# A change to a kernel

A Trainium2 kernel in raw Bass. Each change is traced through the code before it is run; then its result is given, and at the end why.

## The inputs

From the reference program:

~~~python
D_MODEL = 2048
BATCH = 1
SEQ = 512
DEPTH = 1
N_MIXERS = 4
D_FF = 4 * D_MODEL
EPS = 1e-6
NEG = -1e30
FORCE = 1e30
CONV_WIDTH = 31
NSA_HEADS = 16
NSA_HEAD_DIM = D_MODEL // NSA_HEADS
NSA_KV_GROUPS = 4
NSA_HPG = NSA_HEADS // NSA_KV_GROUPS
CMP_BLOCK = 32
CMP_STRIDE = 16
SEL_BLOCK = 64
SEL_TOPK = 16
WINDOW = 512
NSA_Q_CHUNK = 32
POOL_WINDOWS = (2, 4, 8, 16)
POOL_GROUPS = len(POOL_WINDOWS)
POOL_GROUP_DIM = D_MODEL // POOL_GROUPS
MLA_HEADS = 16
MLA_NOPE_DIM = 128
MLA_ROPE_DIM = 64
MLA_V_DIM = 128
MLA_Q_RANK = 512
MLA_KV_RANK = 256
ROPE_THETA = 10000.0
MLA_Q_CHUNK = 128
N_USES = tuple((DEPTH - m + N_MIXERS - 1) // N_MIXERS for m in range(N_MIXERS))
kernel_name = "hybrid_conv_nsa_pool_mla_trunk"
~~~

The reference program's inputs, by name, type and shape:

~~~text
x: float32 [1, 512, 2048]
c: float32 [1, 2048]
ada_w: float32 [1, 2048, 12288]
ada_b: float32 [1, 12288]
norm1_g: float32 [1, 2048]
norm2_g: float32 [1, 2048]
mlp_w1: float32 [1, 2048, 8192]
mlp_w2: float32 [1, 8192, 2048]
final_g: float32 [2048]
conv_w_in: float32 [1, 2048, 4096]
conv_b_in: float32 [1, 4096]
conv_w_dw: float32 [1, 31, 2048]
conv_b_dw: float32 [1, 2048]
conv_ln_g: float32 [1, 2048]
conv_ln_b: float32 [1, 2048]
conv_w_out: float32 [1, 2048, 2048]
conv_b_out: float32 [1, 2048]
nsa_w_q: float32 [0, 2048, 2048]
nsa_w_kv_cmp: float32 [0, 2048, 1024]
nsa_w_kv_slc: float32 [0, 2048, 1024]
nsa_w_kv_win: float32 [0, 2048, 1024]
nsa_cmp_pe: float32 [0, 2, 32, 128]
nsa_cmp_w1: float32 [0, 2, 32, 128, 128]
nsa_cmp_w2: float32 [0, 2, 128, 128]
nsa_w_gate: float32 [0, 2048, 48]
nsa_b_gate: float32 [0, 48]
nsa_w_o: float32 [0, 2048, 2048]
pool_w: float32 [0, 4, 512, 512]
pool_b: float32 [0, 2048]
pool_scale: float32 [0, 2048]
mla_w_dq: float32 [0, 2048, 512]
mla_q_norm_g: float32 [0, 512]
mla_w_uq: float32 [0, 512, 3072]
mla_w_dkv: float32 [0, 2048, 320]
mla_kv_norm_g: float32 [0, 256]
mla_w_uk: float32 [0, 256, 2048]
mla_w_uv: float32 [0, 256, 2048]
mla_w_o: float32 [0, 2048, 2048]
~~~

## The kernel

This version passes the check below. Parts that the changes do not touch are left out, as marked.

~~~python
from contextlib import ExitStack
import numpy as np
import concourse.bass as bass
from concourse import mybir
F32 = mybir.dt.float32
F32R = mybir.dt.float32r
ALU = mybir.AluOpType
ACT = mybir.ActivationFunctionType
ET = mybir.EngineType
P = 128
D = 2048
T = 512
KC = D // P
FF = 4 * D
BLK = 8
NBLK = FF // P // BLK
TAPS = 31
EPS = 1e-6
TILES = 16
U = TILES * P
RAW = 4
# ... lines 22 to 31 stand in the diff
COL, _n = {}, 0
for _name, _w in PARAMS:
    COL[_name] = _n
    _n += _w
NPAR = _n
def trunk_kernel(nc, xT, c, w, ada, par, out):
    x_d = xT.rearrange("(k p) t -> p k t", p=P)
    out_d = out.rearrange("(k p) t -> p k t", p=P)
    with ExitStack() as ctx:
        def sb(name, shape, dt=F32, scope=ctx):
            return scope.enter_context(nc.sbuf_tensor(name, shape, dt))
        def sem(name):
            return ctx.enter_context(nc.semaphore(name))
        xb = sb("xb", [P, KC * T])
        hhi = sb("hhi", [P, KC * T], F32R)
        hlo = sb("hlo", [P, KC * T], F32R)
        raw = sb("raw", [P, RAW, U])
        whi = sb("whi", [P, WS, U], F32R)
        wlo = sb("wlo", [P, WS, U], F32R)
        pr = sb("pr", [P, NPAR])
        mod = sb("mod", [P, ADA])
        modb = sb("modb", [P, ADA])
        b1p = sb("b1p", [P, 2 * KC])
        g1b = sb("g1b", [P, KC])
        rstd = sb("rstd", [P, T])
        ta = sb("ta", [P, T])
# ... lines 58 to 75 stand in the diff
            return buf[:, bass.ds(k * T + lo, n)]
        def col(name, k, n=1):
            return pr[:, bass.ds(COL[name] + k, n)]
        x_in = [sem(f"x_in{i}") for i in range(4)]
        xr_in = [sem(f"xr_in{i}") for i in range(4)]
        c_in, par_in = sem("c_in"), sem("par_in")
# ... lines 82 to 88 stand in the diff
        unit_done = sem("unit_done")
        ada_mul = sem("ada_mul")
        ada_used = sem("ada_used")
        small = sem("small")
        xsq_done = sem("xsq_done")
# ... lines 94 to 100 stand in the diff
        hhi_done = sem("hhi_done")
        hlo_done = sem("hlo_done")
        sig_done = sem("sig_done")
        glu_done = sem("glu_done")
        conv_done = sem("conv_done")
        csq_done = sem("csq_done")
        s1_done = sem("s1_done")
        s2_done = sem("s2_done")
        yg_done = sem("yg_done")
        x1_done = sem("x1_done")
        x1sq_done = sem("x1sq_done")
        ss1_done = sem("ss1_done")
        relu_done = sem("relu_done")
        dsq_done = sem("dsq_done")
        dhi_done = sem("dhi_done")
        dlo_done = sem("dlo_done")
# ... lines 117 to 126 stand in the diff
            eng.wait_ge(ada_in[a % 2], 16 * (a // 2 + 1) + 8 * off)
        @block.sync
        def _(sp):
            sp.dma_start(csb[:], c.partition_broadcast(P)).then_inc(c_in, 16)
            sp.dma_start(pr[:], par).then_inc(par_in, 16)
            for i in range(4):
                sp.dma_start(xb[:, 4 * i * T:4 * (i + 1) * T].rearrange("p (k t) -> p k t", t=T),
                             x_d[:, 4 * i:4 * i + 4, :]).then_inc(x_in[i], 16)
            def load_unit(q, off=0):
                if q >= RAW:
                    sp.wait_ge(wlo_done, q - RAW + 1 + off)
                sp.dma_start(raw[:, q % RAW:q % RAW + 1, :], w[:, bass.ds(q + off, 1), :]
                             ).then_inc(raw_in[q % RAW], 16)
            def load_ada(a, off=0):
                if a >= 2:
                    sp.wait_ge(ada_used, a - 1 + off)
                sp.dma_start(adar[:, a % 2:a % 2 + 1, :], ada[:, bass.ds(a + off, 1), :]
                             ).then_inc(ada_in[a % 2], 16)
            a = 0
            for q in range(A0, A1):
                for _ in range(4):
                    load_ada(a)
                    a += 1
                load_unit(q)
# ... lines 151 to 197 stand in the diff
                t = slice(tile * P, (tile + 1) * P)
                out = ps[:, bank, :]
                pe.matmul(out, whi[:, slot, t], xhi, start=first, stop=False, skip_group_check=True)
                pe.matmul(out, whi[:, slot, t], xlo, start=False, stop=False, skip_group_check=True)
                return pe.matmul(out, wlo[:, slot, t], xhi, start=False, stop=last, skip_group_check=True)
            def outer_unit(q, s, h0, i=None):
                i, first = (0, s == 0) if i is None else (i, False)
                pe.wait_ge(wlo_done, 2 * i + (q + s + 1))
                for kk in range(2):
                    k = 4 * i + (2 * s + kk)
                    pe.wait_ge(hlo_done, k + (h0 + 1))
                    for o in range(8):
                        last = product(o, s, 8 * kk + o, ch(hhi, k), ch(hlo, k), first and kk == 0, False)
                last.then_inc(unit_done, 1)
            def outer_units(q, h0):
                for s in range(2):
                    outer_unit(q, s, h0)
                with loop(ET.PE, 1, 4) as i:
                    for s in range(2):
                        outer_unit(q, s, h0, i)
            def inner_unit(slot, bank, seen):
                pe.wait_ge(wlo_done, seen)
# ... lines 220 to 230 stand in the diff
                for s in range(2):
                    pe.wait_ge(glu_done, 2 * i + (3 + s))
# ... lines 233 to 241 stand in the diff
                inner_unit(s, s, B1 + s + 1)
            with loop(ET.PE, 1, 4) as i:
                for s in range(2):
# ... lines 245 to 251 stand in the diff
                for nn in range(2):
                    for k in range(BLK):
                        if wait_hidden is not None and nn == 0:
                            pe.wait_ge(dlo_done, wait_hidden + (k + 1))
                        last = product(4 + 2 * (m % 2) + nn, m % 2, 8 * nn + k, ch(dhi, k), ch(dlo, k),
                                       k == 0, k == BLK - 1)
                last.then_inc(unit_done, 1)
            def w2_block(b):
                pe.wait_ge(x2_done, 16 * b + 1)
                pe.wait_ge(relu_done, 8 * b + 6)
                w2_unit(0, 16 * b + (W2_0 + 1), 8 * b)
                w2_unit(1, 16 * b + (W2_0 + 2))
                with loop(ET.PE, 1, 4) as i:
                    for s in range(2):
                        pe.wait_ge(x2_done, 16 * b + 4 * i + (2 * s - 1))
                        w2_unit(s, 16 * b + 2 * i + (W2_0 + s + 1))
            with loop(ET.PE, 0, NBLK - 1) as b:
                w2_block(b)
                with loop(ET.PE, 0, 4) as i:
                    for s in range(2):
                        pe.wait_ge(relu_done, 8 * b + 2 * i + (BLK + s - 1))
# ... lines 273 to 279 stand in the diff
                wait_raw(act, q, off)
# ... lines 281 to 304 stand in the diff
                act.activation(sig[:], ps[:, bank, :], ACT.Sigmoid, bias=col("b_in", c + KC)).then_inc(sig_done, 1)
            def c_square(c):
                act.wait_ge(conv_done, c + 2)
                act.wait_ge(s2_done, c + 1)
                act.activation(sq[:], ch(xb, c), ACT.Square).then_inc(csq_done, 1)
            split_hi(8)
            act.wait_ge(unit_done, A1)
            for c in range(4):
                sigmoid(c, 2 * c + 1, c)
                if c == 0:
                    split_hi(9)
            def ada_sum(a, off):
                act.wait_ge(ada_mul, a - 2 * KC + 1 + off)
                act.activation(adar[:, a % 2, :], adar[:, a % 2, :], ACT.Copy,
                               accum_out=mod[:, bass.ds(a + off, 1)]).then_inc(ada_used, 1)
            with loop(ET.Activation, 0, 6) as i:
                for s in range(2):
                    split_hi(A1 + 2 + 2 * s, 4 * i)
# ... lines 323 to 346 stand in the diff
                    act.wait_ge(x1_done, n)
                act.activation(sig[:], ps[:, bank, :], ACT.Identity, scale=modb[:, M_G1 + n:M_G1 + n + 1],
                               bias=g1b[:, n:n + 1]).then_inc(yg_done, 1)
            def x1_square(n):
                act.wait_ge(x1_done, n + 1)
                if n:
                    act.wait_ge(ss1_done, n)
                act.activation(sq[:], ch(xb, n), ACT.Square).then_inc(x1sq_done, 1)
            act.wait_ge(small, SMALL_G1)
            act.wait_ge(unit_done, B1)
            gated(0, 0)
            gated(1, 1)
            split_hi(B1 + 1)
            for n in range(2, 8):
                gated(n, n)
                x1_square(n - 2)
# ... lines 363 to 413 stand in the diff
            def chain(ins):
                steps[0] += 1
# ... lines 416 to 431 stand in the diff
                s = adar[:, a % 2, :]
                dve.scalar_tensor_tensor(s, s, 1.0, csb[:], ALU.mult, ALU.mult,
                                         accum_out=mod[:, bass.ds(a + off, 1)]).then_inc(ada_used, 1)
            def lo_part(k, n, src):
                dve.wait_ge(hhi_done, n + 1)
                dve.tensor_tensor(ch(hlo, k), src[:], f(ch(hhi, k)), ALU.subtract).then_inc(hlo_done, 1)
# ... lines 438 to 456 stand in the diff
                                  ALU.mult, ALU.add).then_inc(hf_ready, 1)
            a0_chunk(0)
            with loop(ET.DVE, 1, KC) as k:
                a0_chunk(k)
            lo_part(KC - 1, KC - 1, tb)
            steps[0] += KC
            n_small = 2 + 2 * KC
            def glu(c, bank):
                dve.wait_ge(sig_done, c + 1)
                dve.scalar_tensor_tensor(ch(xb, c), ps[:, bank, :], col("b_in", c), sig[:], ALU.add, ALU.mult
                                         ).then_inc(glu_done, 1)
            def conv(c, bank, n0):
                acc0 = ps[:, bank, :]
                def tap(j):
                    return col("w_dw", c * TAPS + j)
# ... lines 472 to 488 stand in the diff
                for s in range(2):
                    conv(2 * i + s, 4 + s, 2 * TAPS * i + (steps[0] + TAPS * s))
                    glu(2 * i + (4 + s), 2 * s)
            steps[0] += 12 * TAPS
            for c in range(12, KC):
# ... lines 494 to 569 stand in the diff
            dve.tensor_tensor(modb[:, M_SH2:M_SH2 + KC], mod[:, M_SH2:M_SH2 + KC], col("ada_b", M_SH2, KC), ALU.add
                              ).then_inc(small, 1)
            dve.wait_ge(small, SMALL_G1 + 2)
# ... lines 573 to 604 stand in the diff
            dve.wait_ge(ada_used, ADA)
            dve.tensor_tensor(modb[:, M_G2:M_G2 + KC], mod[:, M_G2:M_G2 + KC], col("ada_b", M_G2, KC), ALU.add
# ... lines 607 to 623 stand in the diff
                    if m == 0:
                        dve.wait_ge(x2_done, 16 * b + 1)
                    x2(m)
                    split_lo(W2_0 + m + 2, 16 * b)
                for j in range(BLK):
                    hidden_lo(BLK + j, 8 * b)
                    split_lo(W2_0 + BLK + j + 2, 16 * b)
            q = W2_0 + 16 * (NBLK - 1)
            for m in range(BLK):
                dve.wait_ge(unit_done, q + m + 1)
                if m == 0:
                    dve.wait_ge(x2_done, 16 * (NBLK - 1) + 1)
# ... lines 636 to 649 stand in the diff
                pool.wait_ge(whi_done, q + 1 + off)
                pool.tensor_tensor(wlo[:, q % WS, :], raw[:, q % RAW, :], f(whi[:, q % WS, :]), ALU.subtract
                                   ).then_inc(wlo_done, 1)
            def c_sums(c):
                pool.wait_ge(conv_done, c + 2)
                pool.wait_ge(s1_done, c + 1)
                pool.tensor_tensor(s1[:], s1[:], ch(xb, c), ALU.add).then_inc(s1_done, 1)
# ... lines 657 to 662 stand in the diff
                split_lo(q)
            pool.wait_ge(ada_used, 2 * KC)
            pool.wait_ge(cs_ready, 1)
            with loop(ET.Pool, 0, 6) as i:
# ... lines 667 to 679 stand in the diff
def _units(w_in, w_out, w1, w2):
    every = list(range(KC))
    in_cols = [h * KC + c for c in range(4) for h in range(2)]
    for j in range(8):
        yield _tiles(w_in, [2 * j, 2 * j + 1], in_cols)
    for c in range(4, KC):
# ... lines 686 to 691 left out
    for b in range(NBLK):
        for j in range(BLK):
            if b == 0:
                yield _tiles(w1, [2 * j, 2 * j + 1], list(range(8)))
            else:
                yield _tiles(w1, every, [BLK * b + j])
        rows = list(range(BLK * b, BLK * (b + 1)))
        for m in range(BLK):
            yield np.concatenate([_tiles(w2, rows, [2 * m + nn]) for nn in range(2)], axis=1)
def kernel(x, c, ada_w, ada_b, norm1_g, norm2_g, mlp_w1, mlp_w2, final_g, conv_w_in, conv_b_in, conv_w_dw,
# ... lines 702 to 704 left out
    def chunks(v):
        return np.asarray(v).reshape(-1, P).T
# ... lines 707 to 710 left out
    ada = np.ascontiguousarray(np.asarray(ada_w)[0].T.reshape(ADA, P, D)[order])
    dw = np.asarray(conv_w_dw)[0].T.reshape(KC, P, TAPS).transpose(1, 0, 2).reshape(P, -1)
    packed = {"ada_b": chunks(np.asarray(ada_b)[0])[:, order], "norm1_g": chunks(norm1_g), "norm2_g": chunks(norm2_g),
              "final_g": chunks(final_g), "b_in": chunks(conv_b_in), "b_dw": chunks(conv_b_dw),
              "ln_g": chunks(conv_ln_g), "ln_b": chunks(conv_ln_b), "b_out": chunks(conv_b_out), "w_dw": dw}
    arrays = {
        "xT": np.ascontiguousarray(np.asarray(x)[0].T),
# ... lines 718 to 720 left out
        "par": np.ascontiguousarray(np.concatenate([packed[name] for name, _ in PARAMS], axis=1)),
# ... lines 722 to 724 left out
    out = nc.dram_tensor("out", (D, T), F32, kind="ExternalOutput").ap()
# ... lines 726 to 728 left out
    return np.ascontiguousarray(r.results[0]["out"].T).reshape(1, T, D)
~~~

## The check

Each version is built for the chip and then run in the instruction-level simulator with its race detector on. The run must end, and the outputs must be finite and agree with the reference within bounds. A version can fail by a data race, a semaphore race, a deadlock, NaN or inf, wrong values, a read of memory that it has not written, or a refusal by the build. The simulator fills memory that was never written with NaN and refuses most reads of bytes that still belong to an earlier tile. The race detector takes semaphore waits and drains, with what follows from them, as order. Queue order serves between TensorE's matmuls and transposes, except in the row-tile case below; on another engine it does not order a compute instruction's write after an earlier compute instruction's read, whatever the distance. It also counts as data races, when nothing orders them, two engines on one PSUM bank and 32-partition quadrant, reads included; two matmuls from different row tiles of one tiling mode into one bank and quadrant; and two Pool instructions in which different Q7 cores both read or both write the same 16 partitions, the cores being counted from each operand's start partition. A wait on an engine's compute instruction covers its earlier compute instructions. Most reads of SBUF or PSUM bytes last written under another tensor's name are refused, padding included.

## Change 1, to the kernel above

~~~diff
--- before.py
+++ after.py
@@ -22,10 +22,11 @@
 WS = 2
 A0, A1, B0, B1, C0, W2_0 = 0, 8, 32, 40, 48, 56
 NUNITS = C0 + 2 * BLK * NBLK
-LO_POOL = B0 + 2
+LO_POOL = W2_0 + 2
 M_G1, M_SC2, M_SH2, M_G2 = 2 * KC, 3 * KC, 4 * KC, 5 * KC
 ADA = 6 * KC
-ADA_A1, ADA_B0, ADA_B1, ADA_C0 = 24, 12, 16, 12
+ADA_A1, ADA_B0, ADA_B1, ADA_C0 = 12, 18, 18, 16
+FIN_POOL = 11
 SMALL_G1 = 2 * KC + 4
 PARAMS = [("ada_b", ADA), ("norm1_g", KC), ("norm2_g", KC), ("final_g", KC), ("b_in", 2 * KC), ("b_dw", KC),
           ("ln_g", KC), ("ln_b", KC), ("b_out", KC), ("w_dw", KC * TAPS)]
@@ -58,18 +59,23 @@
         tb = sb("tb", [P, T])
         sq = sb("sq", [P, T])
         ssum = sb("ssum", [P, T])
-        ones = sb("ones", [P, P])
+        st = sb("st", [P, 16])
+        ones = sb("ones", [P, 1])
+        ident = sb("ident", [P, P])
+        dump = sb("dump", [P, 1])
         with ExitStack() as early:
             csb = sb("csb", [P, D], scope=early)
             adar = sb("adar", [P, 2, D], scope=early)
             sig = sb("sig", [P, T], scope=early)
-            acc1 = sb("acc1", [P, T], scope=early)
+            pacc = sb("pacc", [P, T], scope=early)
             s1 = sb("s1", [P, T], scope=early)
             s2 = sb("s2", [P, T], scope=early)
         dhi = sb("dhi", [P, BLK * T], F32R)
         dlo = sb("dlo", [P, BLK * T], F32R)
         ps = ctx.enter_context(nc.psum_tensor("ps", [P, 8, T], F32))
         mu = ssum
+        scaled, normed, silus = (ta, s1), (tb, s2), (sq, pacc)
+        relus, squares = (ta, tb), (sq, ssum)
         def f(ap):
             return ap.bitcast(F32)
         def ch(buf, k, lo=0, n=T):
@@ -82,7 +88,7 @@
         raw_in = [sem(f"raw_in{i}") for i in range(RAW)]
         ada_in = [sem(f"ada_in{i}") for i in range(2)]
         out_done = sem("out_done")
-        ones_set = sem("ones_set")
+        ones_set, ident_clear, ident_set = sem("ones_set"), sem("ident_clear"), sem("ident_set")
         cs_ready = sem("cs_ready")
         whi_done = sem("whi_done")
         wlo_done = sem("wlo_done")
@@ -94,7 +100,10 @@
         xsq_used = sem("xsq_used")
         stat_done = sem("stat_done")
         var_done = sem("var_done")
+        root_done = sem("root_done")
+        spread_done = sem("spread_done")
         rstd_done = sem("rstd_done")
+        warm = sem("warm")
         dv = sem("dv")
         ac = sem("ac")
         hf_ready = sem("hf_ready")
@@ -117,10 +126,14 @@
         x2_done = sem("x2_done")
         x2sq_done = sem("x2sq_done")
         ss2_done = sem("ss2_done")
-        fin_done = sem("fin_done")
+        fg_done = sem("fg_done")
+        fin_dve = sem("fin_dve")
+        fin_pool = sem("fin_pool")
         block = ctx.enter_context(nc.Block())
         def loop(eng, n0, n1):
             return nc.Fori(n0, n1, engines=(eng,))
+        def ada_share(n, j):
+            return (j + 1) * n // 8 - j * n // 8
         def wait_raw(eng, q, off=0):
             eng.wait_ge(raw_in[q % RAW], 16 * (q // RAW + 1) + (16 // RAW) * off)
         def wait_ada(eng, a, off=0):
@@ -151,47 +164,39 @@
             load_unit(A1)
             load_unit(A1 + 1)
             with loop(ET.SP, 0, 6) as i:
-                for s in (0, 2):
-                    load_unit(A1 + 2 + s, 4 * i)
-                    load_unit(A1 + 3 + s, 4 * i)
-                    load_ada(2 * KC + s, 4 * i)
-                    load_ada(2 * KC + s + 1, 4 * i)
+                for s in range(2):
+                    load_unit(A1 + 2 + 2 * s, 4 * i)
+                    load_unit(A1 + 3 + 2 * s, 4 * i)
+                    load_ada(2 * KC + s, 2 * i)
             a += ADA_A1
-            for j in range(8):
-                load_unit(B0 + 2 + j)
-                for _ in range(3 if j % 2 else 0):
-                    load_ada(a)
-                    a += 1
-                if j % 2 == 0 and j:
-                    g = j // 2 - 1
-                    sp.wait_ge(hf_ready, KC + 4 * g + 4)
-                    sp.dma_start(xb[:, 4 * g * T:4 * (g + 1) * T].rearrange("p (k t) -> p k t", t=T),
-                                 x_d[:, 4 * g:4 * g + 4, :]).then_inc(xr_in[g], 16)
-            g = 3
-            sp.wait_ge(hf_ready, KC + 4 * g + 4)
-            sp.dma_start(xb[:, 4 * g * T:4 * (g + 1) * T].rearrange("p (k t) -> p k t", t=T),
-                         x_d[:, 4 * g:4 * g + 4, :]).then_inc(xr_in[g], 16)
-            for j in range(8):
-                load_unit(B1 + 2 + j)
-                for _ in range(2):
-                    load_ada(a)
-                    a += 1
-            for j in range(8):
-                load_unit(C0 + 2 + j)
-                for _ in range(2 if j < 6 else 0):
-                    load_ada(a)
-                    a += 1
+            def x_again(g):
+                sp.wait_ge(hf_ready, KC + 4 * g + 4)
+                sp.dma_start(xb[:, 4 * g * T:4 * (g + 1) * T].rearrange("p (k t) -> p k t", t=T),
+                             x_d[:, 4 * g:4 * g + 4, :]).then_inc(xr_in[g], 16)
+            for q0, n_ada in ((B0, ADA_B0), (B1, ADA_B1), (C0, ADA_C0)):
+                for j in range(8):
+                    load_unit(q0 + 2 + j)
+                    for _ in range(ada_share(n_ada, j)):
+                        load_ada(a)
+                        a += 1
+                    if q0 == B0 and j % 2 and j > 1:
+                        x_again(j // 2 - 1)
+                if q0 == B0:
+                    x_again(3)
             assert a == ADA
             load_unit(W2_0 + 2)
             load_unit(W2_0 + 3)
             with loop(ET.SP, 1, (NUNITS - W2_0) // RAW) as i:
                 for q in range(RAW):
                     load_unit(W2_0 + q, 4 * i)
-            for n in range(0, KC, 2):
-                sp.wait_ge(fin_done, n + 2)
-                sp.dma_start(out_d[:, n:n + 2, :], xb[:, n * T:(n + 2) * T].rearrange("p (k t) -> p k t", t=T)
+            stores = [(fin_dve, n, min(2, FIN_POOL - n)) for n in range(0, FIN_POOL, 2)]
+            for i, n in enumerate(range(FIN_POOL, KC)):
+                stores.insert(2 * i + 1, (fin_pool, n, 1))
+            for done, n, m in stores:
+                sp.wait_ge(done, n + m - (FIN_POOL if done is fin_pool else 0))
+                sp.dma_start(out_d[:, n:n + m, :], xb[:, n * T:(n + m) * T].rearrange("p (k t) -> p k t", t=T)
                              ).then_inc(out_done, 16)
-            sp.wait_ge(out_done, 16 * (KC // 2))
+            sp.wait_ge(out_done, 16 * len(stores))
         @block.tensor
         def _(pe):
             def product(bank, slot, tile, xhi, xlo, first, last):
@@ -220,11 +225,23 @@
                 for k in range(KC):
                     last = product(bank, slot, k, ch(hhi, k), ch(hlo, k), k == 0, k == KC - 1)
                 last.then_inc(unit_done, 1)
+            def token_sums(bank, col0, src, start):
+                for j in range(T // P):
+                    last = pe.matmul(ps[:, bank, col0 + j:col0 + j + 1], src[:, j * P:(j + 1) * P], ones[:],
+                                     start=start and j == 0, stop=False, skip_group_check=True)
+                return last
+            def spread(bank, col0):
+                for j in range(T // P):
+                    last = pe.matmul(ps[:, bank, j * P:(j + 1) * P], st[:, col0 + j:col0 + j + 1].to_broadcast([P, P]),
+                                     ident[:], start=j == 0, stop=False, skip_group_check=True)
+                last.then_inc(spread_done, 1)
             pe.wait_ge(ones_set, 1)
             for k in range(KC):
                 pe.wait_ge(xsq_done, k + 1)
-                s = pe.matmul(ps[:, 7, :], ones[:], (sq if k % 2 else sig)[:], start=k == 0, stop=k == KC - 1)
-                s.then_inc(xsq_used, 1)
+                token_sums(6, 0, sq if k % 2 else sig, k == 0).then_inc(xsq_used, 1)
+            pe.wait_ge(ident_set, 1)
+            pe.wait_ge(root_done, 1)
+            spread(7, 8)
             pe.wait_ge(rstd_done, 1)
             outer_units(A0, 0)
             with loop(ET.PE, 0, 6) as i:
@@ -233,9 +250,12 @@
                     inner_unit(0, 2 * s, 4 * i + (A1 + 2 * s + 1))
                     inner_unit(1, 2 * s + 1, 4 * i + (A1 + 2 * s + 2))
             pe.wait_ge(s1_done, KC + 1)
-            pe.matmul(ps[:, 6, :], ones[:], s1[:], start=True, stop=True).then_inc(stat_done, 1)
+            token_sums(0, 0, s1, True)
             pe.wait_ge(s2_done, KC + 1)
-            pe.matmul(ps[:, 7, :], ones[:], s2[:], start=True, stop=True).then_inc(stat_done, 1)
+            token_sums(0, 4, s2, False).then_inc(stat_done, 1)
+            pe.wait_ge(root_done, 2)
+            spread(1, 8)
+            spread(2, 12)
             outer_units(B0, KC)
             for s in range(2):
                 pe.wait_ge(yg_done, s + 1)
@@ -245,7 +265,9 @@
                     pe.wait_ge(yg_done, 2 * i + (7 + s))
                     inner_unit(s, s, 2 * i + (B1 + s + 1))
             pe.wait_ge(ss1_done, KC)
-            pe.matmul(ps[:, 2, :], ones[:], ssum[:], start=True, stop=True).then_inc(stat_done, 1)
+            token_sums(2, 0, ssum, True).then_inc(stat_done, 1)
+            pe.wait_ge(root_done, 3)
+            spread(3, 8)
             outer_units(C0, 2 * KC)
             def w2_unit(m, seen, wait_hidden=None):
                 pe.wait_ge(wlo_done, seen)
@@ -273,7 +295,9 @@
                         inner_unit(s, s, 16 * b + 2 * i + (W2_0 + BLK + s + 1))
             w2_block(NBLK - 1)
             pe.wait_ge(ss2_done, KC)
-            pe.matmul(ps[:, 2, :], ones[:], ssum[:], start=True, stop=True).then_inc(stat_done, 1)
+            token_sums(0, 0, ssum, True).then_inc(stat_done, 1)
+            pe.wait_ge(root_done, 4)
+            spread(1, 8)
         @block.scalar
         def _(act):
             def split_hi(q, off=0):
@@ -281,24 +305,36 @@
                 if q >= WS:
                     act.wait_ge(unit_done, q - WS + 1 + off)
                 act.activation(whi[:, q % WS, :], raw[:, q % RAW, :], ACT.Copy).then_inc(whi_done, 1)
-            def root(n):
+            def preload(func):
+                act.wait_ge(ones_set, 1)
+                act.activation(dump[:], ones[:], func).then_inc(warm, 1)
+            def root(n, bank, mean_bank=None):
                 act.wait_ge(var_done, n)
-                act.activation(rstd[:], ta[:], ACT.Sqrt).then_inc(rstd_done, 1)
-            def h_hi(k, n):
+                act.activation(st[:, 8:12], st[:, 4:8], ACT.Sqrt).then_inc(root_done, 1)
+                if mean_bank is not None:
+                    preload(ACT.Silu)
+                act.wait_ge(spread_done, n + (n > 2))
+                act.activation(rstd[:], ps[:, bank, :], ACT.Copy).then_inc(rstd_done, 1)
+                if mean_bank is not None:
+                    act.wait_ge(spread_done, n + 1)
+                    act.activation(mu[:], ps[:, mean_bank, :], ACT.Copy).then_inc(rstd_done, 1)
+            def h_hi(k, n, src):
                 act.wait_ge(hf_ready, n + 1)
-                act.activation(ch(hhi, k), tb[:], ACT.Copy).then_inc(hhi_done, 1)
+                act.activation(ch(hhi, k), src[:], ACT.Copy).then_inc(hhi_done, 1)
             act.wait_ge(c_in, 16)
             act.activation(csb[:], csb[:], ACT.Silu).then_inc(cs_ready, 1)
+            preload(ACT.Sqrt)
             for k in range(KC):
                 act.wait_ge(x_in[k // 4], 16)
                 if k >= 2:
                     act.wait_ge(xsq_used, k - 1)
                 act.activation((sq if k % 2 else sig)[:], ch(xb, k), ACT.Square).then_inc(xsq_done, 1)
-            root(1)
+            root(1, 7)
+            preload(ACT.Sigmoid)
             for j in range(8):
-                h_hi(2 * j, 2 * j)
+                h_hi(2 * j, 2 * j, tb)
                 split_hi(j)
-                h_hi(2 * j + 1, 2 * j + 1)
+                h_hi(2 * j + 1, 2 * j + 1, tb)
             act.wait_ge(par_in, 16)
             def sigmoid(c, bank, n):
                 act.wait_ge(glu_done, n)
@@ -323,24 +359,28 @@
                     split_hi(A1 + 3 + 2 * s, 4 * i)
                     act.wait_ge(unit_done, 4 * i + (A1 + 2 * s + 2))
                     sigmoid(2 * i + (4 + s), 2 * s + 1, 2 * i + (4 + s))
-                    ada_sum(2 * KC + 2 * s, 4 * i)
-                    ada_sum(2 * KC + 2 * s + 1, 4 * i)
+                    ada_sum(2 * KC + s, 2 * i)
                     c_square(2 * i + s)
+            preload(ACT.Sqrt)
             for c in range(12, KC):
                 c_square(c)
-            root(2)
+            root(2, 1, 2)
             def z(k):
-                act.wait_ge(hf_ready, KC + k + 1)
-                act.wait_ge(hlo_done, KC + k)
-                act.activation(sq[:], tb[:], ACT.Silu, scale=col("ln_g", k), bias=col("ln_b", k)).then_inc(ac, 1)
-                act.wait_ge(ac, k + 1)
-                act.activation(ch(hhi, k), sq[:], ACT.Copy).then_inc(hhi_done, 1)
+                if k < KC:
+                    act.wait_ge(hf_ready, KC + k + 1)
+                    if k >= 2:
+                        act.wait_ge(hlo_done, KC + k - 1)
+                    act.activation(silus[k % 2][:], normed[k % 2][:], ACT.Silu, scale=col("ln_g", k),
+                                   bias=col("ln_b", k)).then_inc(ac, 1)
+                if k:
+                    act.wait_ge(ac, k)
+                    act.activation(ch(hhi, k - 1), silus[(k - 1) % 2][:], ACT.Copy).then_inc(hhi_done, 1)
             for k in range(4):
                 z(k)
             for j in range(7):
                 split_hi(B0 + 2 + j)
-                for k in (4 + 2 * j, 5 + 2 * j):
-                    if k < KC:
+                for k in range(4 * j + 4, 4 * j + 8):
+                    if k <= KC:
                         z(k)
             def gated(n, bank):
                 if n:
@@ -363,51 +403,62 @@
             x1_square(6)
             for j in range(8):
                 n = 8 + j
+                if j == 7:
+                    preload(ACT.Sqrt)
                 act.wait_ge(unit_done, B1 + j + 1)
                 gated(n, j % 2)
                 split_hi(B1 + j + 2)
                 x1_square(n - 1)
             x1_square(15)
-            root(3)
+            root(3, 3)
             for k in range(4):
-                h_hi(k, 2 * KC + k)
+                h_hi(k, 2 * KC + k, normed[k % 2])
             for j in range(7):
                 split_hi(C0 + 2 + j)
-                for k in (4 + 2 * j, 5 + 2 * j):
+                for k in range(4 * j + 4, 4 * j + 8):
                     if k < KC:
-                        h_hi(k, 2 * KC + k)
+                        h_hi(k, 2 * KC + k, normed[k % 2])
             def hidden(j, bank, off=0):
                 n = j + off
-                if j:
-                    act.wait_ge(dlo_done, n)
-                act.activation(ta[:], ps[:, bank, :], ACT.Relu).then_inc(relu_done, 1)
+                if j >= 2:
+                    act.wait_ge(dlo_done, n - 1)
+                act.activation(relus[j % 2][:], ps[:, bank, :], ACT.Relu).then_inc(relu_done, 1)
                 act.wait_ge(relu_done, n + 1)
-                act.activation(sq[:], ta[:], ACT.Square).then_inc(dsq_done, 1)
-                act.wait_ge(dsq_done, n + 1)
-                act.activation(ch(dhi, j % BLK), sq[:], ACT.Copy).then_inc(dhi_done, 1)
+                act.activation(squares[j % 2][:], relus[j % 2][:], ACT.Square).then_inc(dsq_done, 1)
+            def hidden_hi(j, off=0):
+                act.wait_ge(dsq_done, j + 1 + off)
+                act.activation(ch(dhi, j % BLK), squares[j % 2][:], ACT.Copy).then_inc(dhi_done, 1)
             act.wait_ge(ada_used, ADA)
             act.wait_ge(unit_done, W2_0)
-            hidden(0, 0)
-            split_hi(W2_0 + 1)
-            for j in range(1, BLK):
+            for j in range(BLK):
                 hidden(j, j)
+                if j:
+                    hidden_hi(j - 1)
+                if j == 3:
+                    split_hi(W2_0 + 1)
+            hidden_hi(BLK - 1)
             with loop(ET.Activation, 0, NBLK - 1) as b:
                 for m in range(BLK):
                     split_hi(W2_0 + m + 2, 16 * b)
                 for j in range(BLK):
                     act.wait_ge(unit_done, 16 * b + (W2_0 + BLK + j + 1))
                     hidden(BLK + j, j % 2, 8 * b)
+                    hidden_hi(BLK + j, 8 * b)
                     split_hi(W2_0 + BLK + j + 2, 16 * b)
             q = W2_0 + 16 * (NBLK - 1)
             for m in range(BLK):
                 if m < BLK - 2:
                     split_hi(q + m + 2)
+                if m == BLK - 2:
+                    preload(ACT.Sqrt)
                 for n in (2 * m, 2 * m + 1):
                     act.wait_ge(x2_done, 16 * (NBLK - 1) + n + 2)
-                    if n:
-                        act.wait_ge(ss2_done, n)
-                    act.activation(sq[:], ch(xb, n), ACT.Square).then_inc(x2sq_done, 1)
-            root(4)
+                    if n >= 2:
+                        act.wait_ge(ss2_done, n - 1)
+                    act.activation((ta if n % 2 else sq)[:], ch(xb, n), ACT.Square).then_inc(x2sq_done, 1)
+                    act.wait_ge(x2sq_done, n + 1)
+                    act.activation(ch(xb, n), ch(xb, n), ACT.Copy, scale=col("final_g", n)).then_inc(fg_done, 1)
+            root(4, 1)
         @block.vector
         def _(dve):
             steps = [0]
@@ -416,16 +467,16 @@
                 ins.then_inc(dv, 1)
                 dve.wait_ge(dv, steps[0])
             dve.memset(ones[:], 1.0).then_inc(ones_set, 1)
-            dve.memset(acc1[:, 0:1], 0.0).then_inc(conv_done, 1)
+            dve.memset(pacc[:, 0:1], 0.0).then_inc(conv_done, 1)
             dve.wait_ge(par_in, 16)
             dve.tensor_scalar(b1p[:, 0:KC], pr[:, COL["ada_b"]:COL["ada_b"] + 2 * KC:2], 1.0, None, ALU.add
                               ).then_inc(small, 1)
             dve.tensor_scalar(b1p[:, KC:2 * KC], col("ada_b", M_SC2, KC), 1.0, None, ALU.add).then_inc(small, 1)
             def variance(bank):
-                chain(dve.tensor_scalar(tb[:], ps[:, bank, :], 1.0 / D, EPS, ALU.mult, ALU.add))
-                dve.reciprocal(ta[:], tb[:]).then_inc(var_done, 1)
+                chain(dve.tensor_scalar(st[:, 0:4], ps[:, bank, 0:4], 1.0 / D, EPS, ALU.mult, ALU.add))
+                dve.reciprocal(st[:, 4:8], st[:, 0:4]).then_inc(var_done, 1)
             dve.wait_ge(xsq_used, KC)
-            variance(7)
+            variance(6)
             dve.wait_ge(cs_ready, 1)
             def ada_reduce(a, off=0):
                 wait_ada(dve, a, off)
@@ -438,19 +489,24 @@
             def a0_chunk(k):
                 first = isinstance(k, int)
                 ada_reduce(0, 2 * k)
-                if not first:
-                    lo_part(k - 1, k - 1, tb)
-                ada_reduce(1, 2 * k)
                 if first:
                     dve.wait_ge(rstd_done, 1)
+                else:
+                    dve.wait_ge(hf_ready, k)
                 dve.tensor_tensor(ta[:], ch(xb, k), rstd[:], ALU.mult).then_inc(dv, 1)
-                dve.wait_ge(ada_used, 2 * k + 2)
+                ada_reduce(1, 2 * k)
+                dve.wait_ge(ada_used, 2 * k + 1)
                 dve.wait_ge(small, 2 * k + 2)
                 dve.scalar_tensor_tensor(modb[:, bass.ds(2 * k, 1)], mod[:, bass.ds(2 * k, 1)],
                                          b1p[:, bass.ds(k, 1)], col("norm1_g", k), ALU.add, ALU.mult
                                          ).then_inc(small, 1)
+                if not first:
+                    lo_part(k - 1, k - 1, tb)
+                dve.wait_ge(ada_used, 2 * k + 2)
                 dve.tensor_tensor(modb[:, bass.ds(2 * k + 1, 1)], mod[:, bass.ds(2 * k + 1, 1)],
                                   col("ada_b", 2 * k + 1), ALU.add).then_inc(small, 1)
+                if not first:
+                    dve.wait_ge(hlo_done, k)
                 dve.wait_ge(small, 2 * k + 4)
                 dve.wait_ge(dv, k + (steps[0] + 1))
                 dve.tensor_scalar(tb[:], ta[:], modb[:, bass.ds(2 * k, 1)], modb[:, bass.ds(2 * k + 1, 1)],
@@ -472,17 +528,17 @@
                 dve.wait_ge(glu_done, c + 1)
                 dve.tensor_scalar(acc0, ch(xb, c), tap(30), col("b_dw", c), ALU.mult, ALU.add).then_inc(dv, 1)
                 dve.wait_ge(conv_done, c + 1)
-                dve.tensor_scalar(acc1[:, 1:T], ch(xb, c, 0, T - 1), tap(29), None, ALU.mult).then_inc(dv, 1)
+                dve.tensor_scalar(pacc[:, 1:T], ch(xb, c, 0, T - 1), tap(29), None, ALU.mult).then_inc(dv, 1)
                 n = 2
                 for j in range(28, -1, -1):
                     s = TAPS - 1 - j
-                    acc = acc1[:, s:T] if j % 2 else acc0[:, s:T]
+                    acc = pacc[:, s:T] if j % 2 else acc0[:, s:T]
                     dve.wait_ge(dv, n0 + (n - 1))
                     dve.scalar_tensor_tensor(acc, ch(xb, c, 0, T - s), tap(j), acc, ALU.mult, ALU.add
                                              ).then_inc(dv, 1)
                     n += 1
                 dve.wait_ge(dv, n0 + n)
-                dve.tensor_tensor(ch(xb, c), acc0, acc1[:], ALU.add).then_inc(conv_done, 1)
+                dve.tensor_tensor(ch(xb, c), acc0, pacc[:], ALU.add).then_inc(conv_done, 1)
             for c in range(4):
                 glu(c, 2 * c)
             with loop(ET.DVE, 0, 6) as i:
@@ -494,76 +550,66 @@
                 conv(c, 4 + c % 2, steps[0])
                 steps[0] += TAPS
             dve.wait_ge(stat_done, 1)
-            chain(dve.tensor_scalar(mu[:], ps[:, 6, :], 1.0 / D, None, ALU.mult))
-            chain(dve.tensor_tensor(ta[:], mu[:], mu[:], ALU.mult))
-            dve.wait_ge(stat_done, 2)
-            chain(dve.scalar_tensor_tensor(tb[:], ps[:, 7, :], 1.0 / D, ta[:], ALU.mult, ALU.subtract))
-            chain(dve.tensor_scalar(tb[:], tb[:], 0.0, EPS, ALU.max, ALU.add))
-            dve.reciprocal(ta[:], tb[:]).then_inc(var_done, 1)
-            dve.wait_ge(ada_used, 2 * KC + ADA_A1)
+            chain(dve.tensor_scalar(st[:, 12:16], ps[:, 0, 0:4], 1.0 / D, None, ALU.mult))
+            chain(dve.tensor_tensor(st[:, 0:4], st[:, 12:16], st[:, 12:16], ALU.mult))
+            chain(dve.scalar_tensor_tensor(st[:, 0:4], ps[:, 0, 4:8], 1.0 / D, st[:, 0:4], ALU.mult, ALU.subtract))
+            chain(dve.tensor_scalar(st[:, 0:4], st[:, 0:4], 0.0, EPS, ALU.max, ALU.add))
+            dve.reciprocal(st[:, 4:8], st[:, 0:4]).then_inc(var_done, 1)
+            def z(k):
+                if k < KC:
+                    if k >= 2:
+                        dve.wait_ge(hf_ready, KC + k - 1)
+                    dve.tensor_tensor(scaled[k % 2][:], ch(xb, k), mu[:], ALU.subtract).then_inc(dv, 1)
+                    steps[0] += 1
+                if k >= 2:
+                    lo_part(k - 2, KC + k - 2, silus[k % 2])
+                if k < KC:
+                    dve.wait_ge(dv, steps[0])
+                    dve.tensor_tensor(normed[k % 2][:], scaled[k % 2][:], rstd[:], ALU.mult).then_inc(hf_ready, 1)
+            def split_lo(q, off=0):
+                dve.wait_ge(whi_done, q + 1 + off)
+                dve.tensor_tensor(wlo[:, q % WS, :], raw[:, q % RAW, :], f(whi[:, q % WS, :]), ALU.subtract
+                                  ).then_inc(wlo_done, 1)
+            dve.wait_ge(rstd_done, 3)
+            a = 2 * KC + ADA_A1
+            for k in range(KC + 2):
+                z(k)
+                if k % 2:
+                    ada_reduce(a)
+                    a += 1
+            while a < 2 * KC + ADA_A1 + ADA_B0:
+                ada_reduce(a)
+                a += 1
+            dve.wait_ge(ada_used, M_SC2)
             dve.tensor_tensor(modb[:, M_G1:M_G1 + KC], mod[:, M_G1:M_G1 + KC], col("ada_b", M_G1, KC), ALU.add
                               ).then_inc(small, 1)
             dve.wait_ge(small, n_small + 1)
             dve.tensor_tensor(g1b[:], modb[:, M_G1:M_G1 + KC], col("b_out", 0, KC), ALU.mult).then_inc(small, 1)
             assert n_small + 2 == SMALL_G1
-            def z(k):
-                dve.wait_ge(hf_ready, KC + k)
-                chain(dve.tensor_tensor(ta[:], ch(xb, k), mu[:], ALU.subtract))
-                if k:
-                    lo_part(k - 1, KC + k - 1, sq)
-                dve.tensor_tensor(tb[:], ta[:], rstd[:], ALU.mult).then_inc(hf_ready, 1)
-            def split_lo(q, off=0):
-                dve.wait_ge(whi_done, q + 1 + off)
-                dve.tensor_tensor(wlo[:, q % WS, :], raw[:, q % RAW, :], f(whi[:, q % WS, :]), ALU.subtract
-                                  ).then_inc(wlo_done, 1)
-            dve.wait_ge(rstd_done, 2)
-            for k in range(4):
-                z(k)
-            a = 2 * KC + ADA_A1
-            dve.wait_ge(wlo_done, LO_POOL)
-            for j in range(7):
-                for k in (4 + 2 * j, 5 + 2 * j):
-                    if k < KC:
-                        z(k)
-                if j == 5:
-                    lo_part(KC - 1, 2 * KC - 1, sq)
-                if j:
-                    split_lo(B0 + 1 + j)
-                if j % 2:
-                    for _ in range(3):
-                        ada_reduce(a)
-                        a += 1
-            split_lo(B0 + 8)
             def x1(n):
                 dve.wait_ge(yg_done, n + 1)
                 dve.wait_ge(xr_in[n // 4], 16)
                 dve.tensor_tensor(ch(xb, n), sig[:], ch(xb, n), ALU.add).then_inc(x1_done, 1)
-            def add_squares(n, done, seen, base):
-                dve.wait_ge(seen, base + n + 1)
+            def add_squares(n, done, seen, src=sq):
+                dve.wait_ge(seen, n + 1)
                 if n == 0:
-                    dve.tensor_copy(ssum[:], sq[:]).then_inc(done, 1)
+                    dve.tensor_copy(ssum[:], src[:]).then_inc(done, 1)
                 else:
                     dve.wait_ge(done, n)
-                    dve.tensor_tensor(ssum[:], ssum[:], sq[:], ALU.add).then_inc(done, 1)
+                    dve.tensor_tensor(ssum[:], ssum[:], src[:], ALU.add).then_inc(done, 1)
             x1(0)
             x1(1)
-            split_lo(B1 + 1)
             for n in range(2, 8):
                 x1(n)
-                add_squares(n - 2, ss1_done, x1sq_done, 0)
-            add_squares(6, ss1_done, x1sq_done, 0)
-            for _ in range(3):
-                ada_reduce(a)
-                a += 1
+                add_squares(n - 2, ss1_done, x1sq_done)
+            add_squares(6, ss1_done, x1sq_done)
             for j in range(8):
+                for _ in range(ada_share(ADA_B1, j)):
+                    ada_reduce(a)
+                    a += 1
                 x1(8 + j)
-                split_lo(B1 + j + 2)
-                add_squares(7 + j, ss1_done, x1sq_done, 0)
-                if j < 7:
-                    for _ in range(2):
-                        ada_reduce(a)
-                        a += 1
-            add_squares(15, ss1_done, x1sq_done, 0)
+                add_squares(7 + j, ss1_done, x1sq_done)
+            add_squares(15, ss1_done, x1sq_done)
             dve.wait_ge(ada_used, M_G2)
             dve.scalar_tensor_tensor(modb[:, M_SC2:M_SC2 + KC], mod[:, M_SC2:M_SC2 + KC], 1.0, b1p[:, KC:2 * KC],
                                      ALU.mult, ALU.add).then_inc(small, 1)
@@ -573,32 +619,28 @@
             dve.tensor_tensor(modb[:, M_SC2:M_SC2 + KC], modb[:, M_SC2:M_SC2 + KC], col("norm2_g", 0, KC), ALU.mult
                               ).then_inc(small, 1)
             dve.wait_ge(small, SMALL_G1 + 3)
-            dve.wait_ge(stat_done, 3)
+            dve.wait_ge(stat_done, 2)
             variance(2)
             def h2(k):
-                dve.wait_ge(hf_ready, 2 * KC + k)
-                chain(dve.tensor_tensor(ta[:], ch(xb, k), rstd[:], ALU.mult))
-                if k:
-                    lo_part(k - 1, 2 * KC + k - 1, tb)
-                    dve.wait_ge(hlo_done, 2 * KC + k)
-                dve.tensor_scalar(tb[:], ta[:], modb[:, M_SC2 + k:M_SC2 + k + 1], modb[:, M_SH2 + k:M_SH2 + k + 1],
-                                  ALU.mult, ALU.add).then_inc(hf_ready, 1)
-            dve.wait_ge(rstd_done, 3)
-            for k in range(4):
+                if k < KC:
+                    if k >= 2:
+                        dve.wait_ge(hf_ready, 2 * KC + k - 1)
+                    dve.tensor_tensor(scaled[k % 2][:], ch(xb, k), rstd[:], ALU.mult).then_inc(dv, 1)
+                    steps[0] += 1
+                if k >= 2:
+                    lo_part(k - 2, 2 * KC + k - 2, normed[k % 2])
+                if k < KC:
+                    dve.wait_ge(dv, steps[0])
+                    if k >= 2:
+                        dve.wait_ge(hlo_done, 2 * KC + k - 1)
+                    dve.tensor_scalar(normed[k % 2][:], scaled[k % 2][:], modb[:, M_SC2 + k:M_SC2 + k + 1],
+                                      modb[:, M_SH2 + k:M_SH2 + k + 1], ALU.mult, ALU.add).then_inc(hf_ready, 1)
+            dve.wait_ge(rstd_done, 4)
+            for k in range(KC + 2):
                 h2(k)
-            for j in range(7):
-                for k in (4 + 2 * j, 5 + 2 * j):
-                    if k < KC:
-                        h2(k)
-                if j == 5:
-                    lo_part(KC - 1, 3 * KC - 1, tb)
-                if j:
-                    split_lo(C0 + 1 + j)
-                for _ in range(2):
-                    if a < ADA:
-                        ada_reduce(a)
-                        a += 1
-            split_lo(C0 + 8)
+                if k % 2 and a < ADA:
+                    ada_reduce(a)
+                    a += 1
             while a < ADA:
                 ada_reduce(a)
                 a += 1
@@ -607,17 +649,16 @@
                               ).then_inc(x2_done, 1)
             def hidden_lo(j, off=0):
                 dve.wait_ge(dhi_done, j + 1 + off)
-                dve.tensor_tensor(ch(dlo, j % BLK), sq[:], f(ch(dhi, j % BLK)), ALU.subtract).then_inc(dlo_done, 1)
+                dve.tensor_tensor(ch(dlo, j % BLK), squares[j % 2][:], f(ch(dhi, j % BLK)), ALU.subtract).then_inc(dlo_done, 1)
             def x2(m, off=0):
                 for nn in range(2):
                     n = 2 * m + nn
                     dve.scalar_tensor_tensor(ch(xb, n), ps[:, 4 + 2 * (m % 2) + nn, :],
                                              modb[:, M_G2 + n:M_G2 + n + 1], ch(xb, n), ALU.mult, ALU.add
                                              ).then_inc(x2_done, 1)
-            hidden_lo(0)
-            split_lo(W2_0 + 1)
-            for j in range(1, BLK):
+            for j in range(BLK):
                 hidden_lo(j)
+            dve.wait_ge(wlo_done, LO_POOL)
             with loop(ET.DVE, 0, NBLK - 1) as b:
                 for m in range(BLK):
                     dve.wait_ge(unit_done, 16 * b + (W2_0 + m + 1))
@@ -636,14 +677,14 @@
                 x2(m)
                 if m < BLK - 2:
                     split_lo(q + m + 2)
-                add_squares(2 * m, ss2_done, x2sq_done, 0)
-                add_squares(2 * m + 1, ss2_done, x2sq_done, 0)
-            dve.wait_ge(stat_done, 4)
-            variance(2)
-            dve.wait_ge(rstd_done, 4)
-            for n in range(KC):
-                dve.scalar_tensor_tensor(ch(xb, n), ch(xb, n), col("final_g", n), rstd[:], ALU.mult, ALU.mult
-                                         ).then_inc(fin_done, 1)
+                add_squares(2 * m, ss2_done, x2sq_done, sq)
+                add_squares(2 * m + 1, ss2_done, x2sq_done, ta)
+            dve.wait_ge(stat_done, 3)
+            variance(0)
+            dve.wait_ge(fg_done, KC)
+            dve.wait_ge(rstd_done, 5)
+            for n in range(FIN_POOL):
+                dve.tensor_tensor(ch(xb, n), ch(xb, n), ps[:, 1, :], ALU.mult).then_inc(fin_dve, 1)
         @block.gpsimd
         def _(pool):
             def split_lo(q, off=0):
@@ -657,6 +698,10 @@
                 pool.wait_ge(csq_done, c + 1)
                 pool.wait_ge(s2_done, c + 1)
                 pool.tensor_tensor(s2[:], s2[:], sq[:], ALU.add).then_inc(s2_done, 1)
+            pool.memset(ident[:], 0.0).then_inc(ident_clear, 1)
+            pool.wait_ge(ident_clear, 1)
+            pool.affine_select(out=ident[:], in_=ident[:], compare_op=ALU.not_equal, fill=1.0, base=0,
+                               pattern=[[-1, P]], channel_multiplier=1).then_inc(ident_set, 1)
             pool.memset(s1[:], 0.0).then_inc(s1_done, 1)
             pool.memset(s2[:], 0.0).then_inc(s2_done, 1)
             for q in range(A0, A1 + 2):
@@ -667,13 +712,17 @@
                 for s in range(2):
                     split_lo(A1 + 2 + 2 * s, 4 * i)
                     split_lo(A1 + 3 + 2 * s, 4 * i)
-                    for a in (2 * KC + 2 * s, 2 * KC + 2 * s + 1):
-                        wait_ada(pool, a, 4 * i)
-                        pool.tensor_tensor(adar[:, a % 2, :], adar[:, a % 2, :], csb[:], ALU.mult
-                                           ).then_inc(ada_mul, 1)
+                    wait_ada(pool, 2 * KC + s, 2 * i)
+                    pool.tensor_tensor(adar[:, s, :], adar[:, s, :], csb[:], ALU.mult).then_inc(ada_mul, 1)
                     c_sums(2 * i + s)
             for c in range(12, KC):
                 c_sums(c)
+            for q in range(B0 + 2, LO_POOL):
+                split_lo(q)
+            pool.wait_ge(fg_done, KC)
+            pool.wait_ge(rstd_done, 5)
+            for n in range(FIN_POOL, KC):
+                pool.tensor_tensor(ch(xb, n), ch(xb, n), rstd[:], ALU.mult).then_inc(fin_pool, 1)
 def _tiles(m, rows, cols):
     t = m.reshape(m.shape[0] // P, P, m.shape[1] // P, P)[rows][:, :, cols]
     return t.transpose(1, 0, 2, 3).reshape(P, -1)
~~~

### Trace

1. The hunks in order.
 - Constants: `LO_POOL` 34→58, ada split 12/18/18/16, `FIN_POOL` = 11.
 - Buffers: `st`, `ones` [P,1], `ident`, `dump`, `pacc` for `acc1`; aliases `scaled`, `normed`, `silus`, `relus`, `squares`.
 - Semaphores: `ident_clear`, `ident_set`, `root_done`, `spread_done`, `warm`, `fg_done`, `fin_dve`, `fin_pool`.
 - SP: ada loads respread, `x_again`, 11 stores.
 - PE: `token_sums`, `spread` in banks 6/7, 0/1/2, 2/3, 0/1.
 - ACT: `root`, `preload`, pipelined `z`, `hidden`/`hidden_hi`, in-place final scale.
 - DVE: reordered `a0_chunk`, pipelined `z`/`h2`, no weight splits before unit 58.
 - Pool: identity, units 34..57, final chunks 11..15.

2. Space. Large buffers: 32+32+32+32+16+16 KiB = 163840 B. The early scope is 8+16+2+2+2+2 = 32 KiB, equal to `dhi`+`dlo`. Five [P,T] buffers give 10240. `pr` is 736 columns, 2944 B; `mod`, `modb`, `b1p`, `g1b` give 960. New small ones: 64+4+512+4 = 584. The sum is 163840+32768+10240+2944+960+584 = 211336, under about 212,800 even with 32-byte padding. It fits.

3. `token_sums`: out[m,0] = sum over p of src[p, jP+m], so tokens sit on partitions. In bank 6 only k=0, j=0 has start; it clears the bank's bits, j=1..3 overwrite, and k≥1 adds. In bank 0, s1 starts and s2 (`start` False, columns 4..7) finds clear bits and overwrites. This follows the zero-region rule on the Trainium skill's PSUM page.

4. `spread`: the stationary operand is `st` column broadcast and the moving one `ident`, so out[m,n] = st[n,col] on every partition. Is `ident` an identity? The value is p − j; `not_equal` keeps 0 and fills 1 at p=j, with `ident_clear` between the two Pool writes. PE waits `ident_set`. `st` 8:12 comes with `root_done`; 12:16 is chained on DVE before `var_done` 2. Correct.

5. Counts. `spread_done` goes 1; 2,3; 4; 5, and `root` waits n+(n>2): 1, 2 and 3, 4, 5. `rstd_done` goes 1; 2,3; 4; 5, and DVE waits 1, 3, 4, 5. `stat_done` 1,2,3 and `var_done`/`root_done` 1..4 match.

6. Banks. Bank 7 is read by ACT, and PE waits `rstd_done` 1 before `outer_units(A0)`. Banks 0, 1, 2 at the conv statistics: `s1_done` 17 follows `conv_done` 17, after every glu and sigmoid. `outer_units(B0)` needs `hlo_done` 17, which follows DVE's `rstd_done` 3, after ACT read banks 1 and 2. `outer_units(C0)` needs `hlo_done` 33, after `rstd_done` 4, so bank 3 is free. At the end bank 0 and 1 were last read by Relu; the last `w2_block` waits `dlo_done` for all 8. DVE reads bank 1 only after `rstd_done` 5. No conflict.

7. `a0_chunk`, k=5: `hf_ready` 5 orders the rewrite of `ta` after chunk 4's read. `ada_used` 11 covers mod[10], 12 covers mod[11]. `lo_part(4)` waits `hhi_done` 5 (ACT's read of `tb`), and `hlo_done` 5 orders DVE's own read before `tb` is rewritten. k=0 has no predecessor; k=15 is closed by the later `lo_part(KC - 1...)`.

8. `ada` loop: `2*KC+s`, off 2i; i=5, s=1 gives index 43. `wait_ada` gives 16·17+8·10, slot 1's 22nd load, as it should. Can DVE's increment of `ada_used` at index 44 mix with ACT's 43? DVE has waited `rstd_done` 3, which ACT posts after its sums. Totals 32+12+18+18+16 = 96.

9. Pipelined `z`, k=6. DVE waits `hf_ready` 21 (reader of `scaled[0]` done), writes `ta`; `lo_part(4)` waits `hhi_done` 21, which covers Silu's read of `normed[0]`; then `tb` is rewritten. ACT's Silu(6) writes `silus[0]` after `hlo_done` 21 = lo_part(4). The Copy of chunk k−1 waits `ac` k. k=16 does only the last Copy; DVE k=17 does `lo_part(15)`. `h2` adds `hlo_done` 2KC+k−1 before rewriting `normed`, since DVE reads it there. `s1`, `s2` were last read by PE; `stat_done` 1 precedes.

10. Deadlock in B0? DVE reduces 44 at k=1, 45 at k=3, up to 52 at k=17. SP shares are 2,2,2,3,2,2,2,3. SP at j=3 loads unit 37, then 50, 51, 52; load 52 waits `ada_used` 51, i.e. k=13. k=13 needs `lo_part(11)`, hence ACT `z(12)`, behind `split_hi(36)`: raw 36 is loaded at j=2, after ada 47, which waits index 45 at k=3. `unit_done` 35 needs `hlo_done` 22 (k=7) and Pool's unit 34. k=17 needs `z(16)` behind `split_hi(37)`; unit 37 is requested before 50. `x_again(0)` waits `hf_ready` 20. It flows.

11. B1: DVE's j adas follow load of unit 42+j, which needs wlo of unit 38+j, ACT's j−4. After B1, a = 80 = `M_G2`, as waited. C0: index 88 at k=17 is loaded at SP j=4, needing wlo 51, unit 50. `split_hi(50)` needs hlo 34, reached at k=3. It flows too.

12. `wlo_done` has Pool as writer up to 58; DVE waits `LO_POOL` = 58 before its first `split_lo`, unit 58, and those 58 come from Pool alone. `split_hi(57)` at j=3 needs `unit_done` 56, already waited. No semaphore race.

13. `hidden(j)`: wait `dlo_done` n−1 covers DVE's read of `squares[j%2]` from j−2 and, through `dhi_done`, ACT's own earlier reads. j=8: value 7, index 6 done. First writes of `ta`, `tb`, `sq`, `ssum` follow `unit_done` 56, after all of `h2` and PE's read of `ssum`. `dlo` chunks 6, 7 lie on `s1`, `s2`; DVE writes them after `dhi_done`, past the `h_hi` reads. `dhi` covers `csb` and half of `adar`; ACT waits `ada_used` 96.

14. Final: Square(n) waits `x2_done` …+n+2; from n=2 `ss2_done` n−1 frees `sq`/`ta`. The in-place Copy waits `x2sq_done` n+1. DVE and Pool wait `fg_done` 16 and split chunks 0..10 and 11..15. Pool reads `rstd`, not PSUM. Stores: 6+5 = 11, waits 1..5 for Pool, 16·11 at the end. Output is x·g·rstd.

15. `dump` is rewritten by ACT alone; between preloads ACT waits on chains starting from its later instructions (`xsq_used`, `var_done`, `unit_done`), so the writes are ordered. `Copy` with a [P,1] scale fits the ScalarE page's operand list, though Copy's special handling is a small build doubt.

16. Nothing found fails. The riskiest access is the alternating `silus`/`normed` reuse, closed by `act.wait_ge(hlo_done, KC + k - 1)` and `lo_part`'s `hhi_done` wait. Residual doubt lies in build acceptance of the broadcast stationary operand and the Copy scale. The forecast is a pass.

Verdict before the run: it passes the check (chance of passing: 85 in 100).

### Result

The version passed the check.

## Why change 1 passed

A near version failed with a data race:

~~~text
PsumBankConflict: PSUM bank conflict (core 0): Activation READ(ps) and the earlier DVE READ(ps) both use PSUM bank 1, partitions 0-31, and nothing orders them: the earlier instruction is DVE instruction #1178 and engine Activation is only synchronized with DVE instructions through #1167.
Prior Instruction I-5010 : DVE TensorTensor out=[dt.float32@xb_set+5120:[[8192, 128], [1, 512]]] in=[dt.float32@xb_set+5120:[[8192, 128], [1, 512]], dt.float32@ps_set+512:[[4096, 128], [1, 512]]] op=AluOpType.mult  update:S[fin_dve]++1
[cut]
~~~

From that version to this one:

~~~diff
--- before.py
+++ after.py
@@ -683,5 +683,5 @@
             variance(0)
             dve.wait_ge(fg_done, KC)
-            dve.wait_ge(spread_done, 5)
+            dve.wait_ge(rstd_done, 5)
             for n in range(FIN_POOL):
                 dve.tensor_tensor(ch(xb, n), ch(xb, n), ps[:, 1, :], ALU.mult).then_inc(fin_dve, 1)
~~~

The most fragile place is the final scaling. `spread(1, 8)` leaves 1/rms in PSUM bank 1, and two engines read it: ACT in `root(4, 1)`, through `act.activation(rstd[:], ps[:, bank, :], ACT.Copy).then_inc(rstd_done, 1)`, and DVE in `dve.tensor_tensor(ch(xb, n), ch(xb, n), ps[:, 1, :], ALU.mult)`. DVE waits on `dve.wait_ge(rstd_done, 5)`. The fifth increment is that last ACT copy, so ACT has left the bank before DVE enters it. Pool reads only `rstd` in SBUF, after the same count.

The near version waited on `spread_done` 5 instead. That shows only that PE has filled the bank, and it releases ACT and DVE together. Its message names this pair: Activation READ(ps) against a DVE TensorTensor that reads ps and increments `fin_dve`, both on bank 1, with nothing ordering them.

The deciding rule stands in the message and in the Trainium skill's PSUM page: two engines on one bank and quadrant conflict, reads against reads included. The simulator pass does not show that a chip run is clean; a chip was not run.

The trace in hindsight. The forecast was right. Step 6 decided it with "DVE reads bank 1 only after `rstd_done` 5", backed by the count in step 5: 1, then 2 and 3, then 4, then 5. Step 16 ranked the `silus`/`normed` reuse as riskiest, and its waits do close it; the near run shows that the final bank read depends on a single wait.



The result settles step 16's build doubts: the broadcast stationary operand and the Copy with a `[P, 1]` scale, the latter also raised in step 15, were both accepted. No step rested on left-out lines.

To carry over. When a change lets a second engine read a PSUM bank directly while another engine copies the same bank out, check that its wait counts the copy's completion and not only the matmul's, because two reads of one bank and quadrant already conflict.
